# A change to a kernel

A Trainium2 kernel in raw Bass. Each change is traced through the code before it is run; then its result is given, and at the end why.

## The inputs

From the reference program:

~~~python
D_MODEL = 1024
BATCH = 1
SEQ = 512
DEPTH = 1
CHUNK = 64
MIX_WIDTH = D_MODEL
GM_WIDTH = MIX_WIDTH // 2
GM_BLOCK = 128
GM_GROUPS = 4
GM_CH = GM_WIDTH // GM_GROUPS
MLA_HEADS = 8
QK_NOPE = 64
QK_ROPE = 32
QK_DIM = QK_NOPE + QK_ROPE
V_DIM = 64
MLA_WIDTH = MLA_HEADS * V_DIM
Q_LORA = 384
KV_LORA = 256
ROPE_THETA = 10000.0
Q_BLOCK = 128
IN_COLS = 2 * GM_WIDTH + Q_LORA + KV_LORA + QK_ROPE
N_EXPERTS = 64
TOP_K = 8
N_GROUPS = 8
TOPK_GROUPS = 4
EXPERT_FF = 256
SHARED_FF = 256
ROUTED_SCALE = 2.5
EXPERT_BLOCK = 8
EPS = 1e-6
kernel_name = "hybrid_gmlp_mla_moe_adaln_trunk"
_drawn_inputs = setup_inputs
def setup_inputs(seed: int = 0) -> dict:
    key = jax.random.key(seed)
    ks = jax.random.split(key, 32)
    L, D = DEPTH, D_MODEL
    def nrm(k, shape, scale):
        return jax.random.normal(k, shape, dtype=jnp.float32) * scale
    def gain(k, shape):
        return 1.0 + 0.02 * jax.random.normal(k, shape, dtype=jnp.float32)
    offset = jax.random.randint(ks[2], (BATCH, 1), 0, 256, dtype=jnp.int32) * CHUNK
    positions = offset + jnp.arange(SEQ, dtype=jnp.int32)[None, :]
    return {
        "x": nrm(ks[0], (BATCH, SEQ, D), 1.0),
        "c": nrm(ks[1], (BATCH, D), 1.0),
        "positions": positions,
        "norm_mix_g": gain(ks[3], (L, D)),
        "norm_ffn_g": gain(ks[4], (L, D)),
        "w_ada": nrm(ks[5], (L, D, 6 * D), 0.5 * D ** -0.5),
        "b_ada": nrm(ks[6], (L, 6 * D), 0.02),
        "w_in": nrm(ks[7], (L, D, IN_COLS), D ** -0.5),
        "gm_ln_g": gain(ks[8], (L, GM_GROUPS, GM_CH)),
        "gm_ln_b": nrm(ks[9], (L, GM_GROUPS, GM_CH), 0.02),
        "gm_ws": nrm(ks[10], (L, GM_GROUPS, GM_BLOCK, GM_BLOCK), GM_BLOCK ** -0.5),
        "gm_bs": gain(ks[11], (L, GM_GROUPS, GM_BLOCK)),
        "q_a_g": gain(ks[12], (L, Q_LORA)),
        "w_q_up": nrm(ks[13], (L, Q_LORA, MLA_HEADS * QK_DIM), Q_LORA ** -0.5),
        "kv_a_g": gain(ks[14], (L, KV_LORA)),
        "w_kv_up": nrm(ks[15], (L, KV_LORA, MLA_HEADS * (QK_NOPE + V_DIM)), KV_LORA ** -0.5),
        "q_norm_g": gain(ks[16], (L, QK_DIM)),
        "k_norm_g": gain(ks[17], (L, QK_DIM)),
        "out_norm_g": gain(ks[18], (L, MIX_WIDTH)),
        "w_out": nrm(ks[19], (L, MIX_WIDTH, D), MIX_WIDTH ** -0.5),
        "w_router": nrm(ks[20], (L, D, N_EXPERTS), D ** -0.5),
        "router_bias": nrm(ks[21], (L, N_EXPERTS), 0.01),
        "w_exp_gate": nrm(ks[22], (L, N_EXPERTS, D, EXPERT_FF), D ** -0.5),
        "w_exp_up": nrm(ks[23], (L, N_EXPERTS, D, EXPERT_FF), D ** -0.5),
        "w_exp_down": nrm(ks[24], (L, N_EXPERTS, EXPERT_FF, D), EXPERT_FF ** -0.5),
        "w_sh_gate": nrm(ks[25], (L, D, SHARED_FF), D ** -0.5),
        "w_sh_up": nrm(ks[26], (L, D, SHARED_FF), D ** -0.5),
        "w_sh_down": nrm(ks[27], (L, SHARED_FF, D), SHARED_FF ** -0.5),
    }
def setup_inputs(seed=0):
    import zlib
    import numpy as np
    out = dict(_drawn_inputs(seed))
    spreads = {}
    factors = {'norm_mix_g': 4.232,
     'gm_ln_g': 27.906,
     'gm_ln_b': 32.392,
     'gm_bs': 23.117,
     'q_a_g': 8.0,
     'kv_a_g': 4.703,
     'q_norm_g': 5.923,
     'k_norm_g': 8.0,
     'out_norm_g': 3.948,
     'norm_ffn_g': 2.926}
    for name, (base, spread) in spreads.items():
        noise = np.random.default_rng([zlib.crc32(name.encode()), seed]).standard_normal(out[name].shape)
        drawn = base * np.exp(spread * noise) if base else spread * noise
        out[name] = __import__('jax').numpy.asarray(drawn.astype(out[name].dtype))
    for name, factor in factors.items():
        out[name] = (out[name] * factor).astype(out[name].dtype)
    return out
~~~

## The kernel

This version passes the check below. Parts that the changes do not touch are left out, as marked.

~~~python
from contextlib import ExitStack
import numpy as np
import concourse.bass as bass
from concourse import mybir
F32 = mybir.dt.float32
F32R = mybir.dt.float32r
I32 = mybir.dt.int32
ALU = mybir.AluOpType
ACT = mybir.ActivationFunctionType
AX = mybir.AxisListType
P = 128
KB = 1024
# ... lines 13 to 25 left out
def trunk_kernel(nc, a, out):
    S, D = a["x"].shape[1:]
    T = S // P
    C = D // P
    GW = a["gm_ln_g"].shape[1] * a["gm_ln_g"].shape[2]
    GG, GB = a["gm_ws"].shape[1:3]
    QL, KL = a["q_a_g"].shape[1], a["kv_a_g"].shape[1]
    QC, KC = QL // P, KL // P
    QD = a["q_norm_g"].shape[1]
    H = a["w_q_up"].shape[2] // QD
    KVD = a["w_kv_up"].shape[2] // H
    VD = (D - GW) // H
    NOPE = KVD - VD
    ROPE = QD - NOPE
    RH = ROPE // 2
    IN = a["w_in"].shape[2]
    LAT = IN - 2 * GW
    NE, _, FF = a["w_exp_gate"].shape[1:]
    FC = FF // P
    EG = NE // N_GROUPS
    BANK = 512
    ADA = a["w_ada"].shape[2] // BANK
    ADA_FIRST = 4
    HK = C // 2
# ... lines 50 to 55 left out
    with ExitStack() as ctx:
# ... lines 57 to 59 left out
        def at(name, kb, shape, dt=F32):
            return nc.alloc_sbuf_tensor_at(name, shape, dt, offset=base + int(kb * KB))
        def sem(name):
            return ctx.enter_context(nc.semaphore(name))
        bank = [ctx.enter_context(nc.psum_tensor(f"bank{i}", [P, BANK], F32)) for i in range(8)]
        x = at("x_sb", 0, [P, T, D])
        mod = at("mod_rows", 16, [P, 6, D])
        GATE1, SH2, G2, GATE2 = 2, 3, 4, 5
        w_u = at("w_u_sb", 40, [P, C, GW])
        w_v = at("w_v_sb", 56, [P, C, GW])
        w_lat = at("w_lat_sb", 72, [P, C, LAT])
        ada_w = [at(f"ada_w{i}", kb, [P, C, BANK]) for i, kb in enumerate((94, 110, 40))]
        h = at("h_sb", 126, [P, T, D])
        hT = at("hT", 143, [P, C, S])
# ... lines 74 to 80 stand in the diff
        w_q = at("w_q_sb", 126, [P, QC, H * QD])
        w_kv = at("w_kv_sb", 135, [P, KC, H * KVD])
        q = at("q_sb", 96, [P, T, H, QD])
# ... lines 84 to 103 stand in the diff
        PT_BANK, AV_BANK, SIDE = 3, 5, 7
        prob = [at(f"prob{i}", 175 + 2 * i, [P, S]) for i in range(NPB)]
        probT = [at(f"probT{i}", 181 + 2 * i, [P, S]) for i in range(NQB)]
        mixed = at("mixed", 126, [P, T, D])
        w_out = [at(f"w_out{i}", kb, [P, C // 2, D]) for i, kb in enumerate((40, 143))]
        w_out_high = [at(f"w_out_high{i}", kb, [P, C // 4, D], F32R) for i, kb in enumerate((96, 104, 112, 16))]
        w_out_low = [at(f"w_out_low{i}", kb, [P, C // 2, D], F32R) for i, kb in enumerate((40, 143))]
        mixT_high = at("mixT_high", 80, [P, C, S], F32R)
        mixT_low = at("mixT_low", 159, [P, C, S], F32R)
        h2 = at("h2_sb", 126, [P, T, D])
        h2T = at("h2T", 110, [P, C, S])
        w_r = at("w_r_sb", 72, [P, C, NE])
        xtmp = at("xtmp", 76, [P, D])
        shtmp = at("shtmp", 130, [P, D])
# ... lines 118 to 120 left out
        ws_d = at("ws_d", 175.5, [P, FC, D])
# ... lines 122 to 141 left out
        HC = C // 2
# ... lines 143 to 196 left out
        oss = small("oss", [P, T, 2])
# ... lines 198 to 200 left out
        ln_g = small("ln_g", [P, GW])
        ln_b = small("ln_b", [P, GW])
# ... lines 203 to 231 left out
        ld = {n: sem("ld_" + n) for n in ("x", "c", "pos", "gmix", "gffn", "small", "ws", "wlat", "wv", "wu", "wq", "wr", "wsh", "wsd")}
        ld_ada = [sem(f"ld_ada{i}") for i in range(3)]
        ld_first = [ld_ada[0], ld_ada[1], sem("ld_first2"), ld_ada[2], sem("ld_first3")]
        ld_wout = [sem("ld_wout0"), sem("ld_wout1")]
        (consts, dve_step, pool_step, silu_c, col_ok, col_mm, ada_dve, acc_ok, ada_mm, mod_ok, g1_ok,
         g2_ok, ss_ok, std_ok, h_ok, hT_tr, hT_raw, hT_ok, wsT_tr, wsT_ok, proj_mm, proj_ok) = (sem(n) for n in (
            "consts", "dve_step", "pool_step", "silu_c", "col_ok", "col_mm", "ada_dve", "acc_ok", "ada_mm",
            "mod_ok", "g1_ok", "g2_ok", "ss_ok", "std_ok", "h_ok", "hT_tr", "hT_raw", "hT_ok", "wsT_tr", "wsT_ok", "proj_mm", "proj_ok"))
        (stats_ok, vstats_ok, rstd_ok, latn_ok, latT_tr, latT_ok, v_ok, gate_mm, gate_ok, up_mm, up_ok, sq_ok,
         ssq_ok, qkstd_ok, ang_ok, trig_ok, qk_ok, qkT_tr, qkT_ok) = (sem(n) for n in (
            "stats_ok", "vstats_ok", "rstd_ok", "latn_ok", "latT_tr", "latT_ok", "v_ok", "gate_mm", "gate_ok",
            "up_mm", "up_ok", "sq_ok", "ssq_ok", "qkstd_ok", "ang_ok", "trig_ok", "qk_ok", "qkT_tr", "qkT_ok"))
        (s_mm, nmax_ok, exp_ok, pT_tr, pT_ok, av_mm, o_ok, mix_v, oss_ok, mix_ok, mixT_tr, out_mm,
         x1_ok, ss2_ok, h2_ok, st_h2, h2T_tr, h2T_ok, rt_mm, sco_ok, selm_ok, pos_mm, lmat_ok, list_mm,
         list_ok) = (sem(n) for n in (
            "s_mm", "nmax_ok", "exp_ok", "pT_tr", "pT_ok", "av_mm", "o_ok", "mix_v", "oss_ok", "mix_ok",
            "mixT_tr", "out_mm", "x1_ok", "ss2_ok", "h2_ok", "st_h2", "h2T_tr", "h2T_ok", "rt_mm",
            "sco_ok", "selm_ok", "pos_mm", "lmat_ok", "list_mm", "list_ok"))
        flip_set, key_ok, key_tr, found_ok, found_tr, foundT_ok, flip_mm, src_ok, wts_ok, st_w, w_ok = (sem(n) for n in (
# ... lines 251 to 256 stand in the diff
        gu_high_ok = [sem("gu_high0_ok"), sem("gu_high1_ok")]
        gu_low_ok = [sem("gu_low0_ok"), sem("gu_low1_ok")]
        (d_high_ok, d_low_ok, xe_high_ok, xe_low_ok, hwT_high_ok, hwT_low_ok, gu_mm0, st_y, bias_zero, wup_high_ok, wup_ok, latT_low_ok, wout_high_ok, wout_ok, mixT_high_ok, mixT_low_ok) = (sem(n) for n in (
            "d_high_ok", "d_low_ok", "xe_high_ok", "xe_low_ok", "hwT_high_ok", "hwT_low_ok", "gu_mm0", "st_y", "bias_zero", "wup_high_ok", "wup_ok", "latT_low_ok", "wout_high_ok", "wout_ok", "mixT_high_ok", "mixT_low_ok"))
        (oh_ok, idx_mm, idx_ok, xeT_tr, gu_mm, silu_ok, hw_ok, hwT_tr, d_mm,
         oute_ok, st_x, posx_ok) = (sem(n) for n in (
# ... lines 263 to 280 left out
        def wait(eng, s, value):
            if not isinstance(value, int) or value > 0:
                eng.wait_ge(s, value)
        apart_sem = {"sp": sem("sp_apart"), "pool": sem("pool_apart")}
# ... lines 285 to 302 left out
        def ada_buffer(j):
            n = j - ADA_FIRST
            return n % 3, 32 * (n // 3 + 1) + 16
        QK_EARLY = 8
# ... lines 307 to 316 stand in the diff
        w_ada_v = a["w_ada"][0].rearrange("(p c) n -> p c n", c=C)
        def bcast(ap, n):
            return ap.rearrange("l n -> (l n)").unsqueeze(0).to_broadcast([P, n])
        lat_cuts = [(n0, min(n0 + BANK, LAT)) for n0 in range(0, LAT, BANK)]
        NL = len(lat_cuts)
        V0 = T * NL
        U0 = V0 + T
        NI = T * H
        EXTRA0 = NE // 4
        HW = HC // 2
        SPLIT = (HC, HC - 1)
        ups = [(w_q_high[:], w_q_low[:], w_q[:])] + [(w_kv_high[c][:], w_kv_low[:, c], w_kv[:, c]) for c in range(KC)]
        block = ctx.enter_context(nc.Block())
        @block.sync
        def _(sp):
            sp.dma_start(cT[:], a["c"].rearrange("b (p c) -> p (b c)", c=C)).then_inc(ld["c"], 16)
            w_in_v = a["w_in"][0].rearrange("(p c) n -> p c n", c=C)
            for n in range(ADA_FIRST):
                s, k0 = divmod(n, 2)
                src = w_ada_v[:, k0 * HK:(k0 + 1) * HK, s * D:(s + 1) * D]
                if n < ADA_FIRST - 1:
                    sp.dma_start(first_w[n][:], src).then_inc(ld_first[n], 16)
                else:
                    for c in range(0, HK, 2):
                        sp.dma_start(first_w[n][:, c:c + 2], src[:, c:c + 2]).then_inc(ld_first[n + c // 2], 16)
                if n == 0:
                    sp.dma_start(x[:], x_dram).then_inc(ld["x"], 16)
            sp.dma_start(w_lat[:], w_in_v[:, :, 2 * GW:]).then_inc(ld["wlat"], 16)
            sp.wait_ge(bias_zero, 1)
            for j in range(ADA_FIRST, ADA):
                i, _ = ada_buffer(j)
                sp.wait_ge(ada_dve, (1, 2, 4)[i] if j < ADA_FIRST + 3 else j - 2)
                sp.dma_start(ada_w[i][:], w_ada_v[:, :, j * BANK:(j + 1) * BANK]).then_inc(ld_ada[i], 16)
                sp.dma_start(bias0[i][0:1, :], a["b_ada"][:, j * BANK:(j + 1) * BANK]).then_inc(ld_ada[i], 16)
                if j == ADA_FIRST + 2:
                    sp.dma_start(w_v[:], w_in_v[:, :, GW:2 * GW]).then_inc(ld["wv"], 16)
                if j == ADA_FIRST + 4:
                    sp.wait_ge(hT_tr, 2 * T)
                    sp.dma_start(w_q[:], a["w_q_up"][0].rearrange("(p c) n -> p c n", c=QC)).then_inc(ld["wq"], 16)
                    sp.dma_start(w_kv[:], a["w_kv_up"][0].rearrange("(p c) n -> p c n", c=KC)).then_inc(ld["wq"], 16)
            sp.wait_ge(ada_dve, ADA)
            sp.dma_start(w_u[:], w_in_v[:, :, 0:GW]).then_inc(ld["wu"], 16)
            w_out_v = a["w_out"][0].rearrange("(p c) n -> p c n", c=C)
            sp.wait_ge(qk_ok, T)
            sp.dma_start(gffn[:], bcast(a["norm_ffn_g"], D)).then_inc(ld["gffn"], 16)
            sp.wait_ge(proj_mm, U0 + T)
# ... lines 363 to 365 left out
            sp.dma_start(w_r[:], a["w_router"][0].rearrange("(p c) n -> p c n", c=C)).then_inc(ld["wr"], 16)
            for t in range(T - 1):
                sp.wait_ge(h2_ok, t + 1)
                sp.dma_start(h2_dram[t * P:(t + 1) * P, 0:D], h2[:, t]).then_inc(st_h2, 16)
            sp.wait_ge(out_mm, 2 * T)
            for dst, name in ((ws_g, "w_sh_gate"), (ws_u, "w_sh_up")):
                sp.dma_start(dst[:], a[name][0].rearrange("(p c) n -> p c n", c=C)).then_inc(ld["wsh"], 16)
            sp.wait_ge(h2_ok, T)
            sp.dma_start(h2_dram[(T - 1) * P:T * P, 0:D], h2[:, T - 1]).then_inc(st_h2, 16)
            sp.dma_start(ws_d[:], a["w_sh_down"][0].rearrange("(p c) n -> p c n", c=FC)).then_inc(ld["wsd"], 16)
            def load_gate_up(e, i, half):
                for m, w in enumerate(("w_exp_gate", "w_exp_up")):
                    src = a[w][0, bass.ds(e, 1)].rearrange("o (p c) n -> p (o c) n", c=C)[:, half * HC:(half + 1) * HC, :]
                    sp.dma_start(w_gu[half][i][:, m], src).then_inc(ld_gu[half][i], 16)
            def load_down(e, i):
                src = a["w_exp_down"][0, bass.ds(e, 1)].rearrange("o (p c) n -> p (o c) n", c=FC)
                for j in range(FC):
                    sp.dma_start(w_d[i][:, j], src[:, j]).then_inc(ld_d[i], 16)
            def down_step(E):
                wait(sp, d_mm, num(E, -3))
                apart(sp, "sp")
                load_down(num(E), E[1] % 4)
            def step(E):
# ... lines 389 to 393 left out
                for half in range(2):
                    wait(sp, (gu_mm0, gu_mm)[half], num(E, -3))
# ... lines 396 to 415 left out
        def _(pool):
# ... lines 417 to 430 left out
            pool.memset(bias0[0][:], 0.0)
            pool.memset(bias0[1][:], 0.0)
            pool.memset(bias0[2][:], 0.0).then_inc(bias_zero, 1)
            pool.wait_ge(ld["ws"], 16)
            pool.affine_select(out=ws_low[:], in_=ws_raw[:], compare_op=ALU.is_ge, fill=0.0, base=0, pattern=[[0, GG], [-1, GB]], channel_multiplier=1).then_inc(consts, 1)
            pool.wait_ge(qk_ok, T)
            for n, i in enumerate((3, 2, 0, 1)):
                if n % 2 == 0:
                    pool.wait_ge(ld_wout[i // 2], 16)
                if n == 1:
                    pool.wait_ge(qkT_tr, 4 * T)
                part_of = slice(i % 2 * (C // 4), (i % 2 + 1) * (C // 4))
                pool.tensor_copy(w_out_high[i][:], w_out[i // 2][:, part_of]).then_inc(wout_high_ok, 1)
                pool.wait_ge(wout_high_ok, n + 1)
                pool.tensor_tensor(w_out_low[i // 2][:, part_of], w_out[i // 2][:, part_of], w_out_high[i][:].bitcast(F32), ALU.subtract).then_inc(wout_ok, 1)
            pool.wait_ge(selm_ok, 1)
            pool.affine_select(out=flip[:], in_=ones[:], compare_op=ALU.is_equal, fill=0.0, base=1 - P, pattern=[[1, P]], channel_multiplier=1).then_inc(flip_set, 1)
            pool.iota(eblk[:, 0], pattern=[[0, 3], [1, NE]], base=0, channel_multiplier=0, allow_small_or_imprecise_dtypes=True)
            pool.iota(eblk[:, 1], pattern=[[P, 3], [0, NE]], base=P, channel_multiplier=0, allow_small_or_imprecise_dtypes=True).then_inc(pool_step, 1)
            pool.wait_ge(st_h2, 16 * T)
            last_row = pool.to_reg(S - 1)
            def gather(rows, i):
# ... lines 453 to 460 left out
            pool.dma_start(h2_dram.rearrange("(t p) d -> p t d", p=P)[:, :, D:D + NE], wts[:]).then_inc(st_w, 16)
# ... lines 462 to 468 left out
            for t in range(T):
                pool.wait_ge(sh_ok, t + 1)
# ... lines 471 to 491 left out
        def _(pe):
            def three_passes(dst, xh, xl, wh, wl, start, stop):
                pe.matmul(dst, xh, wh, start=start, stop=False)
                pe.matmul(dst, xh, wl, start=False, stop=False)
                return pe.matmul(dst, xl, wh, start=False, stop=stop)
# ... lines 497 to 502 left out
            def ada_sum(j):
                n = j - ADA_FIRST
                pe.wait_ge(acc_ok, n + 1)
                if n >= 2:
                    pe.wait_ge(mod_ok, n - 1)
# ... lines 508 to 517 left out
            def projection(i, t, w, n0, n1):
                if i >= 4:
                    pe.wait_ge(proj_ok, i - 3)
# ... lines 521 to 532 left out
            pe.wait_ge(ld["wlat"], 16)
# ... lines 534 to 545 left out
            pe.wait_ge(ld["wv"], 16)
            for t in range(T):
                projection(V0 + t, t, w_v, 0, GW)
                ada_sum(ADA_FIRST + T + t)
            pe.wait_ge(latn_ok, 1)
            pe.wait_ge(proj_ok, V0 + T)
            for c in range(QC + KC):
                for t in range(T):
                    src = lat[:, t, c:QL:QC] if c < QC else lat[:, t, QL + c - QC:QL + KL:KC]
                    last = pe.transpose(bank[2 + c][:, t * P:(t + 1) * P], src, ident[:])
                last.then_inc(latT_tr, 1)
            pe.wait_ge(wup_ok, 1 + KC)
            pe.wait_ge(latT_low_ok, QC + KC)
# ... lines 559 to 579 stand in the diff
                pe.wait_ge(qk_ok, t + 1)
                for hh in range(4):
                    last = pe.transpose(bank[head_bank(f)][0:QD, hh * P:(hh + 1) * P], (q, k)[s][:, t, half * 4 + hh, :], ident[:])
# ... lines 583 to 593 stand in the diff
            def scores(i):
                t, hd = divmod(i, H)
                if hd == 0:
                    pe.wait_ge(qkT_ok, 4 * t + 4)
                if i >= NSB:
                    pe.wait_ge(exp_ok, i - NSB + 1)
                pe.matmul(bank[i % NSB][:, 0:(t + 1) * P], qT[0:QD, hd, t * P:(t + 1) * P], kT[0:QD, hd, 0:(t + 1) * P], start=True, stop=True).then_inc(s_mm, 1)
            def prob_transposes(i):
                t, hd = divmod(i, H)
                pe.wait_ge(exp_ok, i + 1)
                if i == 0:
                    pe.wait_ge(qkT_ok, QK_EARLY)
                if i >= NTB:
                    pe.wait_ge(pT_ok, i - NTB + 1)
                for kb in range(t + 1):
                    last = pe.transpose(bank[PT_BANK + i % NTB][:, kb * P:(kb + 1) * P], prob[i % NPB][:, kb * P:(kb + 1) * P], ident[:])
                last.then_inc(pT_tr, 1)
# ... lines 611 to 618 stand in the diff
                    last = pe.matmul(bank[AV_BANK + t % 2][:, hd * VD:(hd + 1) * VD], probT[i % NQB][:, kb * P:(kb + 1) * P], vv[:, kb, hd, :], start=(kb == 0), stop=(kb == t))
                last.then_inc(av_mm, 1)
# ... lines 621 to 631 stand in the diff
                elif 0 <= g < GG:
                    if g == 0:
                        pe.wait_ge(qkT_ok, 4 * T)
                        pe.wait_ge(v_ok, T)
                    else:
                        pe.wait_ge(gate_ok, g)
                    gate(g)
            for i in range(NSB - 1):
                scores(i)
            prob_transposes(0)
            for i in range(NI):
                if i + NSB - 1 < NI:
                    scores(i + NSB - 1)
# ... lines 645 to 658 left out
            for t in range(T):
                tokens = slice(t * P, (t + 1) * P)
                for m in range(2):
                    i = 2 * t + m
                    cols = slice(m * BANK, (m + 1) * BANK)
# ... lines 664 to 678 left out
            pe.wait_ge(ld["wr"], 16)
# ... lines 680 to 699 left out
            def shared_down(t):
# ... lines 701 to 703 left out
                if t in (1, 3):
                    pe.wait_ge(sh_ok, t)
# ... lines 706 to 714 left out
            def rows_T(b, loads, n):
                pe.wait_ge(ld_xe[b], loads)
                wait(pe, xe_high_ok, times(n, 2))
                wait(pe, xe_low_ok, times(n, 2))
# ... lines 719 to 721 left out
            def gate_up(i, slot, n, before):
                pe.wait_ge(xe_low_ok, times(n, 2) + 2)
                wait(pe, hw_ok, before)
# ... lines 725 to 733 left out
            def hidden_T(i, n):
                pe.wait_ge(hw_ok, n + 1)
                wait(pe, hwT_low_ok, n)
# ... lines 737 to 739 left out
            def down(slot, n):
                pe.wait_ge(d_low_ok, n + 1)
                pe.wait_ge(hwT_low_ok, n + 1)
                wait(pe, oute_ok, n)
                for m in range(2):
                    cols = slice(m * BANK, (m + 1) * BANK)
# ... lines 746 to 752 left out
            pe.wait_ge(ld["wsh"], 32)
# ... lines 754 to 761 left out
            for t in range(T):
                for t2 in range(t + 1):
                    pe.matmul(bank[6][:, t * NE:(t + 1) * NE], tri[:] if t2 == t else ones[:], selm[:, t2, :], start=(t2 == 0), stop=(t2 == t))
            for t in range(T):
# ... lines 766 to 772 stand in the diff
            shared_down(1)
            pe.wait_ge(found_ok, 1)
            pe.transpose(bank[1][:, 0:P], found[:], ident[:]).then_inc(found_tr, 1)
            pe.wait_ge(foundT_ok, 1)
# ... lines 777 to 785 left out
            pe.wait_ge(sh_ok, 2)
# ... lines 787 to 791 left out
            pe.wait_ge(sh_ok, T)
# ... lines 793 to 810 left out
        def _(act):
            act.dma_start(posi[:], a["positions"].rearrange("b (t p) -> p (b t)", p=P), allow_slow_non_contiguous=True).then_inc(ld["pos"], 16)
            act.dma_start(gmix_col[:], a["norm_mix_g"].rearrange("l (p c) -> p (l c)", c=C)).then_inc(ld["gmix"], 16)
            for s in range(2):
                act.dma_start(b_col[s][:], a["b_ada"][:, s * D:(s + 1) * D].rearrange("l (p c) -> p (l c)", c=C)).then_inc(ld["gmix"], 16)
            act.wait_ge(ld["c"], 16)
            act.activation(cact[:], cT[:], ACT.Silu).then_inc(silu_c, 1)
            def copy_mod(j):
                act.wait_ge(ada_mm, j - ADA_FIRST + 1)
                act.copy(mod[:, j // 2, j % 2 * BANK:(j % 2 + 1) * BANK], bank[j % 2][:]).then_inc(mod_ok, 1)
            act.wait_ge(ld["x"], 16)
# ... lines 822 to 826 left out
            act.activation(ss[:], ss[:], ACT.Sqrt, bias=epsc[:], scale=1.0 / D).then_inc(std_ok, 1)
# ... lines 828 to 830 left out
            def hT_copy(t):
                for half in range(2):
                    act.wait_ge(hT_tr, 2 * t + half + 1)
                    act.copy(hT[:, half * 4:half * 4 + 4, t * P:(t + 1) * P], bank[4 + (2 * t + half) % 4][:].rearrange("p (c n) -> p c n", c=4)).then_inc(hT_raw, 1)
# ... lines 835 to 845 left out
            def load_smalls():
                act.dma_start(ws_raw[:], a["gm_ws"].rearrange("l g t s -> t (l g) s")).then_inc(ld["ws"], 16)
# ... lines 848 to 859 left out
                for dst, src in smalls:
                    act.dma_start(dst, src, allow_slow_non_contiguous=True).then_inc(ld["small"], 16)
            for t in range(T):
                for m, (n0, n1) in enumerate(lat_cuts):
                    i = t * NL + m
                    act.wait_ge(proj_mm, i + 1)
                    act.copy(lat[:, t, n0:n1], bank[2 + i % 4][:, 0:n1 - n0]).then_inc(proj_ok, 1)
# ... lines 867 to 879 left out
            act.wait_ge(ld["wq"], 32)
            act.wait_ge(proj_mm, V0)
            for high, _, whole in ups:
                act.copy(high, whole).then_inc(wup_high_ok, 1)
            def gelu(dst, i, t):
                act.wait_ge(proj_mm, i + 1)
                act.activation(dst[:, t, :], bank[2 + i % 4][:, 0:GW], ACT.Gelu).then_inc(proj_ok, 1)
            for t in range(T):
                gelu(v, V0 + t, t)
                copy_mod(ADA_FIRST + T + t)
            for c in range(QC + KC):
                act.wait_ge(latT_tr, c + 1)
                gain = qa_g[:, c:c + 1] if c < QC else kva_g[:, c - QC:c - QC + 1]
                if c == 0:
                    act.wait_ge(ld["small"], 16 * NSMALL)
                    act.wait_ge(ada_dve, ADA)
                act.activation(latT_high[:, c, :], bank[2 + c][:], ACT.Copy, scale=gain).then_inc(latT_ok, 1)
            act.wait_ge(vstats_ok, 1)
            act.activation(lnmv[:, :, 1], lnmv[:, :, 1], ACT.Sqrt, bias=epsc[:]).then_inc(std_ok, 1)
            HH = H // 2
            def up_copies(t, s):
                for m in (2 * s, 2 * s + 1):
# ... lines 902 to 910 stand in the diff
                if t:
                    act.wait_ge(ssq_ok, 2 * (t - 1) + s + 1)
                act.wait_ge(up_ok, 4 * t + 2 * s + 2)
                act.activation(sq[s][:], q[:, t] if s == 0 else k[:, t, :, 0:NOPE], ACT.Square).then_inc(sq_ok, 1)
            def qk_std(t):
# ... lines 916 to 936 stand in the diff
                t, hd = divmod(i, H)
                act.wait_ge(nmax_ok, i + 1)
                if i >= NPB:
                    act.wait_ge(pT_tr, i - NPB + 1)
                act.activation(prob[i % NPB][:, 0:(t + 1) * P], bank[i % NSB][:, 0:(t + 1) * P], ACT.Exp, bias=nmax[:, t, hd:hd + 1],
                               accum_out=den[:, t, hd:hd + 1]).then_inc(exp_ok, 1)
            def prob_copy(i):
                t, hd = divmod(i, H)
                act.wait_ge(pT_tr, i + 1)
                if i >= NQB:
                    act.wait_ge(av_mm, i - NQB + 1)
                act.copy(probT[i % NQB][:, 0:(t + 1) * P], bank[PT_BANK + i % NTB][:, 0:(t + 1) * P]).then_inc(pT_ok, 1)
# ... lines 949 to 955 stand in the diff
                    act.wait_ge(proj_mm, U0 + T)
# ... lines 957 to 969 stand in the diff
                last = act.activation(mixed[:, t, GW:D], mixed[:, t, GW:D], ACT.Copy, scale=oss[:, t, 1:2])
            last.then_inc(mix_ok, 1)
            for c in range(C):
                act.wait_ge(mixT_tr, c + 1)
                act.activation(mixT_high[:, c, :], bank[c % 6][:], ACT.Copy, scale=on_g[:, c:c + 1]).then_inc(mixT_high_ok, 1)
            def std2(t):
                act.wait_ge(ss2_ok, t + 1)
                act.activation(ss[:, t:t + 1], ss[:, t:t + 1], ACT.Sqrt, bias=epsc[:], scale=1.0 / D).then_inc(std_ok, 1)
            for t in range(T - 1):
                std2(t)
            for t in range(T):
                if t == 1:
                    std2(T - 1)
                for half in range(2):
                    i = 2 * t + half
                    act.wait_ge(h2T_tr, i + 1)
                    act.copy(h2T[:, half * 4:half * 4 + 4, t * P:(t + 1) * P], bank[4 + i % 2][:].rearrange("p (c n) -> p c n", c=4)).then_inc(h2T_ok, 1)
# ... lines 987 to 993 left out
            def shared_hT_copy(t):
# ... lines 995 to 997 left out
                act.copy(hwT[:], bank[7][:, 0:FC * P].rearrange("p (j n) -> p j n", j=FC)).then_inc(shT_ok, 1)
            def gate_up_high(half, i, loads, n):
                act.wait_ge(ld_gu[half][i], loads)
                wait(act, (gu_mm0, gu_mm)[half], n)
                for m in range(2):
                    act.copy(gu_high[half][:, m, 0:SPLIT[half]], w_gu[half][i][:, m, 0:SPLIT[half]]).then_inc(gu_high_ok[half], 1)
            def down_high(i, loads, n):
                act.wait_ge(ld_d[i], loads)
                wait(act, d_mm, n)
                for m in range(2):
                    act.copy(d_high[:, m], w_d[i][:, m]).then_inc(d_high_ok, 1)
            def row_weights(E):
                b = E[1] % 4
                act.wait_ge(ld_xe[b], times(fours(E), 16))
                act.copy(slots[b][:, 1:2], xe[b][:, bass.ds(num(E, D), 1)]).then_inc(w_ok, 1)
            def rows_high(i, n):
                act.wait_ge(xeT_tr, n + 1)
                for m in range(2):
                    rows = bank[m][:].rearrange("p (c n) -> p c n", c=HC)
                    n0, n1 = m * HC, m * HC + SPLIT[m]
                    if SPLIT[m] < HC:
                        act.copy(xeT_raw[i][:, n1:(m + 1) * HC, :], rows[:, SPLIT[m]:HC])
                    act.copy(xeT_high[i][:, n0:n1, :], rows[:, 0:SPLIT[m]]).then_inc(xe_high_ok, 1)
            def silu(i, n, free):
                act.wait_ge(gu_mm, n + 1)
                wait(act, hw_ok, free)
                act.activation(sgate[i][:], bank[2 + i][:, 0:FF], ACT.Silu).then_inc(silu_ok, 1)
            def hidden_high(n):
                act.wait_ge(hwT_tr, n + 1)
                wait(act, d_mm, n)
                act.copy(hwT_high[:], bank[7][:, 0:FC * P].rearrange("p (j n) -> p j n", j=FC)).then_inc(hwT_high_ok, 1)
# ... lines 1029 to 1083 left out
        def _(dve):
            steps = [0]
            def link(ins):
                steps[0] += 1
                ins.then_inc(dve_step, 1)
                dve.wait_ge(dve_step, steps[0])
# ... lines 1090 to 1110 left out
            dve.wait_ge(ld["pos"], 16)
# ... lines 1112 to 1125 left out
            dve.wait_ge(ld["gmix"], 48)
# ... lines 1127 to 1130 left out
            dve.scalar_tensor_tensor(g1_col[:], g1_col[:], 1.0, gmix_col[:], ALU.add, ALU.mult).then_inc(g1_ok, 1)
            dve.wait_ge(g1_ok, 1)
            dve.wait_ge(hT_raw, 2 * T)
            for c in range(C):
                dve.tensor_scalar(hT[:, c, :], hT[:, c, :], g1_col[:, c:c + 1], sh1_col[:, c:c + 1], ALU.mult, ALU.add).then_inc(hT_ok, 1)
# ... lines 1136 to 1150 left out
            def lat_sums(t):
                dve.wait_ge(proj_ok, NL * (t + 1))
# ... lines 1153 to 1159 left out
            for t in range(T):
                ada_block(ADA_FIRST + 1 + t)
                lat_sums(t)
                if t == 2:
                    dve.wait_ge(wsT_tr, 1)
                    dve.tensor_copy(ws_raw[:], bank[6][:].rearrange("p (g n) -> p g n", g=GG)).then_inc(wsT_ok, 1)
# ... lines 1166 to 1172 left out
            for c in range(QC + KC):
                dve.wait_ge(latT_ok, c + 1)
                gain = qa_g[:, c:c + 1] if c < QC else kva_g[:, c - QC:c - QC + 1]
                dve.scalar_tensor_tensor(latT_low[c][:], bank[2 + c][:], gain, latT_high[:, c, :].bitcast(F32), ALU.mult, ALU.subtract).then_inc(latT_low_ok, 1)
            for t in range(T):
                dve.wait_ge(proj_ok, V0 + t + 1)
# ... lines 1179 to 1186 left out
            dve.wait_ge(ld["small"], 16 * NSMALL)
            def layer_norm(t):
                for g in range(GG):
                    s = t * GG + g
                    last = dve.tensor_scalar(v[:, t, g * P:(g + 1) * P], v[:, t, g * P:(g + 1) * P], lnmv[:, s, 0:1], lnmv[:, s, 1:2], ALU.subtract, ALU.mult)
                link(last)
                link(dve.tensor_tensor(v[:, t, :], v[:, t, :], ln_g[:], ALU.mult))
                dve.tensor_tensor(v[:, t, :], v[:, t, :], ln_b[:], ALU.add).then_inc(v_ok, 1)
            dve.wait_ge(trig_ok, 2)
            dve.wait_ge(proj_ok, T * NL)
# ... lines 1197 to 1214 left out
            def qk_norm(t):
# ... lines 1216 to 1219 left out
                dve.tensor_tensor(k[:, t, :, 0:NOPE], k[:, t, :, 0:NOPE], k_rstd.to_broadcast([P, H, NOPE]), ALU.mult)
                link(dve.tensor_tensor(q[:, t], q[:, t], qn_g[:].unsqueeze(1).to_broadcast([P, H, QD]), ALU.mult))
                z1, z2 = q[:, t, :, NOPE:NOPE + RH], q[:, t, :, NOPE + RH:QD]
                cb = cos[:, t, :].unsqueeze(1).to_broadcast([P, H, RH])
                sb_ = sin[:, t, :].unsqueeze(1).to_broadcast([P, H, RH])
# ... lines 1225 to 1227 left out
                dve.tensor_tensor(k[:, t, :, NOPE:QD], kr[:, t, :].unsqueeze(1).to_broadcast([P, H, ROPE]), k_rstd.to_broadcast([P, H, ROPE]), ALU.mult)
                link(dve.tensor_tensor(rt[3][:], z2, cb, ALU.mult))
                dve.tensor_tensor(z1, rt[0][:], rt[1][:], ALU.subtract)
                link(dve.tensor_tensor(z2, rt[2][:], rt[3][:], ALU.add))
# ... lines 1232 to 1239 stand in the diff
                    dve.wait_ge(proj_ok, U0 + T)
# ... lines 1241 to 1250 stand in the diff
                link(dve.memset(bank[i % NSB][0:CHUNK, t * P + CHUNK:(t + 1) * P], NEG))
                dve.tensor_reduce(nmax[:, t, hd:hd + 1], bank[i % NSB][:, 0:(t + 1) * P], AX.X, ALU.max, negate=True).then_inc(nmax_ok, 1)
            def outputs(t):
                dve.wait_ge(av_mm, (t + 1) * H)
# ... lines 1255 to 1277 stand in the diff
                if i % H == 3 and i > H:
                    outputs(i // H - 1)
            outputs(T - 1)
            dve.wait_ge(std_ok, STD_OUT)
            dve.reciprocal(oss[:], oss[:]).then_inc(rstd_ok, 1)
            dve.wait_ge(rstd_ok, RSTD_OUT)
            for t in range(T):
                last = dve.tensor_scalar(mixed[:, t, 0:GW], mixed[:, t, 0:GW], oss[:, t, 0:1], None, ALU.mult)
# ... lines 1286 to 1290 left out
            def residual(t):
                for m in range(2):
                    i = 2 * t + m
                    cols = slice(m * BANK, (m + 1) * BANK)
                    dve.wait_ge(out_mm, i + 1)
                    dve.tensor_tensor(xtmp[:, cols], bank[i % 4][:], mod[:, GATE1, cols], ALU.mult).then_inc(x1_ok, 1)
# ... lines 1297 to 1299 left out
            def norm2(t):
# ... lines 1301 to 1303 left out
                dve.tensor_tensor(h2[:, t], h2[:, t], mod[:, SH2], ALU.add).then_inc(h2_ok, 1)
# ... lines 1305 to 1345 left out
                dve.wait_ge(ssilu_ok, t + 1)
                if t >= 2:
                    dve.wait_ge(shT_tr, t - 1)
                dve.tensor_tensor(hw[t % 2][:], bank[4 + t % 2][:, FF:2 * FF], sgate[t % 2][:], ALU.mult).then_inc(shw_ok, 1)
# ... lines 1350 to 1358 stand in the diff
                dve.tensor_tensor(onehot[:], slots.to_broadcast([P, T, P]), iota_b, ALU.is_equal).then_inc(oh_ok, 1)
            def index_rows(n):
                dve.wait_ge(idx_mm, n + 1)
                dve.tensor_scalar(src_x[:], bank[6][:, 0:1], BIG, None, ALU.add)
# ... lines 1363 to 1376 left out
            def rows_low(i, n):
                for m in range(2):
                    dve.wait_ge(xe_high_ok, times(n, 2) + (m + 1))
                    n0, n1 = m * HC, m * HC + SPLIT[m]
                    lowered(xeT_low[i][:, n0:n1, :], bank[m][:, 0:SPLIT[m] * P].rearrange("p (c n) -> p c n", c=SPLIT[m]), xeT_high[i][:, n0:n1, :]).then_inc(xe_low_ok, 1)
            def hidden(j, i, n):
                dve.wait_ge(silu_ok, n + 1)
                wait(dve, hwT_tr, n + (-1))
                dve.scalar_tensor_tensor(hw[i][:], bank[2 + i][:, FF:2 * FF], slots[j][:, 1:2], sgate[i][:], ALU.mult, ALU.mult).then_inc(hw_ok, 1)
            def hidden_low(n):
                wait(dve, d_mm, n)
                dve.wait_ge(hwT_high_ok, n + 1)
                lowered(hwT_low[:], bank[7][:, 0:FC * P].rearrange("p (j n) -> p j n", j=FC), hwT_high[:]).then_inc(hwT_low_ok, 1)
            def out_copy(i, n, stores):
                dve.wait_ge(d_mm, n + 1)
                wait(dve, st_y, stores)
                for m in range(2):
                    cols = slice(m * BANK, (m + 1) * BANK)
# ... lines 1395 to 1510 left out
~~~

## The check

Each version is built for the chip and then run in the instruction-level simulator with its race detector on. The run must end, and the outputs must be finite and agree with the reference within bounds. A version can fail by a data race, a semaphore race, a deadlock, NaN or inf, wrong values, a read of memory that it has not written, or a refusal by the build. The simulator fills memory that was never written with NaN and refuses most reads of bytes that still belong to an earlier tile. The race detector takes semaphore waits and drains, with what follows from them, as order. Queue order serves between TensorE's matmuls and transposes, except in the row-tile case below; on another engine it does not order a compute instruction's write after an earlier compute instruction's read, whatever the distance. It also counts as data races, when nothing orders them, two engines on one PSUM bank and 32-partition quadrant, reads included; two matmuls from different row tiles of one tiling mode into one bank and quadrant; and two Pool instructions in which different Q7 cores both read or both write the same 16 partitions, the cores being counted from each operand's start partition. A wait on an engine's compute instruction covers its earlier compute instructions. Most reads of SBUF or PSUM bytes last written under another tensor's name are refused, padding included.

## Change 1, to the kernel above

~~~diff
--- before.py
+++ after.py
@@ -74,7 +74,7 @@
         first_w = [at(f"first_w{i}", kb, [P, HK, D]) for i, kb in enumerate((94, 110, 167, 40))]
         acc_sh1 = at("acc_sh1", 159, [P, D])
         acc_g1 = at("acc_g1", 28, [P, D])
-        bias0 = [at(f"bias0_{i}", kb, [P, BANK]) for i, kb in enumerate((163, 165, 16))]
+        bias0 = [at(f"bias0_{i}", kb, [P, BANK]) for i, kb in enumerate((19.5, 21.5, 16))]
         u = at("u_sb", 159, [P, T, GW])
         v = at("v_sb", 167, [P, T, GW])
         lat = at("lat_sb", 175, [P, T, LAT])
@@ -84,20 +84,20 @@
         k = at("k_sb", 108, [P, T, H, QD])
         sq = [at("sq_q", 120, [P, H, QD]), at("sq_k", 123, [P, H, NOPE])]
         rt = [at(f"rope_t{i}", 16 + i / 2, [P, H, RH]) for i in range(4)]
-        kg = at("kg", 19.5, [P, T, ROPE])
-        kr = at("kr", 20, [P, T, ROPE])
-        krt = [at(f"kr_t{i}", 20.5 + i / 4, [P, T, RH]) for i in range(4)]
-        ksq = at("ksq", 21.5, [P, T, ROPE])
-        kbias = at("kbias", 22, [P, T])
+        kg = at("kg", 18, [P, T, ROPE])
+        kr = at("kr", 18.5, [P, T, ROPE])
+        krt = [at(f"kr_t{i}", 19 + i / 4, [P, T, RH]) for i in range(4)]
+        ksq = at("ksq", 20, [P, T, ROPE])
+        kbias = at("kbias", 20.5, [P, T])
         vv = at("vv_sb", 72, [P, T, H, VD])
         qT = at("qT", 80, [P, H, S])
         kT = at("kT", 56, [P, H, S])
         w_q_high = at("w_q_high", 80, [P, QC, H * QD], F32R)
         w_q_low = at("w_q_low", 126, [P, QC, H * QD], F32R)
-        w_kv_high = [at(f"w_kv_high{i}", kb, [P, H * KVD], F32R) for i, kb in enumerate((159, 89))]
+        w_kv_high = [at(f"w_kv_high{i}", kb, [P, H * KVD], F32R) for i, kb in enumerate((163, 89))]
         w_kv_low = at("w_kv_low", 135, [P, KC, H * KVD], F32R)
         latT_high = at("latT_high", 56, [P, QC + KC, S], F32R)
-        latT_low = [at(f"latT_low{i}", kb, [P, S], F32R) for i, kb in enumerate((66, 68, 70, 163, 165))]
+        latT_low = [at(f"latT_low{i}", kb, [P, S], F32R) for i, kb in enumerate((66, 68, 70, 21, 93))]
         assert (QC, KC) == (3, 2)
         NPB, NQB = 3, 2
         NSB, NTB = 3, 2
@@ -251,6 +251,7 @@
             "flip_set", "key_ok", "key_tr", "found_ok", "found_tr", "foundT_ok", "flip_mm", "src_ok", "wts_ok", "st_w", "w_ok"))
         (sgu_mm, ssilu_ok, shw_ok, shT_tr, shT_ok, sd_mm, sh_ok) = (sem(n) for n in (
             "sgu_mm", "ssilu_ok", "shw_ok", "shT_tr", "shT_ok", "sd_mm", "sh_ok"))
+        wsd_ok = sem("wsd_ok")
         ld_gu = [[sem(f"ld_gu{half}_{i}") for i in range(4)] for half in range(2)]
         ld_d = [sem(f"ld_d{i}") for i in range(4)]
         ld_xe = [sem(f"ld_xe{i}") for i in range(4)]
@@ -307,10 +308,11 @@
         def head_bank(f):
             return (PT_BANK, PT_BANK + 1, SIDE)[f % 3] if f < QK_EARLY else SIDE
         def heads_of(i):
-            return i + 5 if i >= 5 else {1: 8, 3: 9}.get(i)
+            return i + 6 if i >= 4 else {1: 8, 3: 9}.get(i)
         def values_of(i):
-            return {0: 1, 2: 2, 4: 3}.get(i)
-        GATE_AT = 11
+            return {0: 2, 2: 3}.get(i)
+        GATE_AT = 10
+        UP_BANKS = 7
         def shared_banks(t):
             return ((3, 2), (3, 2), (4, 5), (4, 5))[t]
         x_dram = a["x"].rearrange("b (t p) d -> p (b t) d", p=P)
@@ -559,21 +561,27 @@
             pe.wait_ge(mod_ok, ADA - ADA_FIRST)
             pe.wait_ge(wsT_ok, 1)
             HQ, HV = H // 2 * QD, H // 2 * KVD
-            for t in range(T):
+            def up_projection(t):
                 for m in range(4):
                     i = 4 * t + m
-                    if i >= 8:
-                        pe.wait_ge(up_ok, i - 7)
+                    if i >= UP_BANKS:
+                        pe.wait_ge(up_ok, i - UP_BANKS + 1)
                     c0, cn, n0, n1 = (0, QC, m * HQ, (m + 1) * HQ) if m < 2 else (QC, KC, (m - 2) * HV, (m - 1) * HV)
                     tokens = slice(t * P, (t + 1) * P)
                     for c in range(cn):
                         wh, wl = (w_q_high[:, c, n0:n1], w_q_low[:, c, n0:n1]) if m < 2 else (w_kv_high[c][:, n0:n1], w_kv_low[:, c, n0:n1])
-                        last = three_passes(bank[i % 8][:, 0:n1 - n0], latT_high[:, c0 + c, tokens], latT_low[c0 + c][:, tokens], wh, wl, c == 0, c == cn - 1)
+                        last = three_passes(bank[i % UP_BANKS][:, 0:n1 - n0], latT_high[:, c0 + c, tokens], latT_low[c0 + c][:, tokens], wh, wl, c == 0, c == cn - 1)
                     last.then_inc(up_mm, 1)
-            def u_projection(t, b):
+            def u_projection(t):
                 for c in range(C):
-                    last = pe.matmul(bank[b][:, 0:GW], hT[:, c, t * P:(t + 1) * P], w_u[:, c, :], start=(c == 0), stop=(c == C - 1))
+                    last = pe.matmul(bank[SIDE][:, 0:GW], hT[:, c, t * P:(t + 1) * P], w_u[:, c, :], start=(c == 0), stop=(c == C - 1))
                 last.then_inc(proj_mm, 1)
+            up_projection(0)
+            up_projection(1)
+            pe.wait_ge(ld["wu"], 16)
+            u_projection(0)
+            up_projection(2)
+            up_projection(3)
             def head_transposes(f):
                 t, r = divmod(f, 4)
                 s, half = divmod(r, 2)
@@ -583,11 +591,12 @@
                 last.then_inc(qkT_tr, 1)
             def gate(g):
                 pe.matmul(bank[SIDE][:], ws_raw[:, g, :], v[:, :, g * P:(g + 1) * P], start=True, stop=True).then_inc(gate_mm, 1)
-            pe.wait_ge(ld["wu"], 16)
-            pe.wait_ge(up_ok, 4 * T - 1)
-            u_projection(0, AV_BANK + 1)
+            pe.wait_ge(proj_ok, U0 + 1)
+            u_projection(1)
             pe.wait_ge(up_ok, 4 * T)
             for f in range(QK_EARLY):
+                if f == 2:
+                    pe.wait_ge(proj_ok, U0 + 2)
                 if f >= 3:
                     pe.wait_ge(qkT_ok, f - 2)
                 head_transposes(f)
@@ -611,8 +620,6 @@
             def weighted_values(i):
                 t, hd = divmod(i, H)
                 pe.wait_ge(pT_ok, i + 1)
-                if i == H:
-                    pe.wait_ge(proj_ok, U0 + 1)
                 if hd == 0 and t >= 2:
                     pe.wait_ge(o_ok, t - 1)
                 for kb in range(t + 1):
@@ -621,11 +628,11 @@
             def beside_head(i):
                 t, f, g = values_of(i), heads_of(i), i - GATE_AT
                 if t is not None:
-                    pe.wait_ge(qkT_ok, QK_EARLY + t - 1)
-                    u_projection(t, SIDE)
+                    pe.wait_ge(qkT_ok, QK_EARLY + t - 2)
+                    u_projection(t)
                 elif f is not None and f < 4 * T:
-                    if f < QK_EARLY + 3:
-                        pe.wait_ge(proj_ok, U0 + f - QK_EARLY + 2)
+                    if f < QK_EARLY + 2:
+                        pe.wait_ge(proj_ok, U0 + f - QK_EARLY + 3)
                     else:
                         pe.wait_ge(qkT_ok, f)
                     head_transposes(f)
@@ -766,7 +773,7 @@
                 last = pe.matmul(bank[6][:, T * NE:(T + 1) * NE], ones[:], selm[:, t, :], start=(t == 0), stop=(t == T - 1))
             last.then_inc(pos_mm, 1)
             shared_hT(0)
-            pe.wait_ge(ld["wsd"], 16)
+            pe.wait_ge(wsd_ok, FC)
             shared_down(0)
             shared_gu(2)
             shared_hT(1)
@@ -902,9 +909,9 @@
                     i = 4 * t + m
                     act.wait_ge(up_mm, i + 1)
                     if s == 0:
-                        act.copy(q[:, t, m * HH:(m + 1) * HH, :], bank[i % 8][:, 0:HH * QD].rearrange("p (h d) -> p h d", h=HH)).then_inc(up_ok, 1)
+                        act.copy(q[:, t, m * HH:(m + 1) * HH, :], bank[i % UP_BANKS][:, 0:HH * QD].rearrange("p (h d) -> p h d", h=HH)).then_inc(up_ok, 1)
                     else:
-                        src = bank[i % 8][:].rearrange("p (h d) -> p h d", h=HH)
+                        src = bank[i % UP_BANKS][:].rearrange("p (h d) -> p h d", h=HH)
                         act.copy(k[:, t, (m - 2) * HH:(m - 1) * HH, 0:NOPE], src[:, :, 0:NOPE])
                         act.copy(vv[:, t, (m - 2) * HH:(m - 1) * HH, :], src[:, :, NOPE:KVD]).then_inc(up_ok, 1)
             def squares(t, s):
@@ -916,21 +923,26 @@
                 act.wait_ge(ssq_ok, 2 * t + 2)
                 act.activation(qkss[:, 0, t, :], qkss[:, 0, t, :], ACT.Sqrt, bias=epsc[:], scale=1.0 / QD)
                 act.activation(qkss[:, 1, t, :], qkss[:, 1, t, :], ACT.Sqrt, bias=kbias[:, t:t + 1], scale=1.0 / QD).then_inc(qkstd_ok, 1)
-            for t in range(T):
-                for s in range(2):
-                    up_copies(t, s)
-                    squares(t, s)
-                qk_std(t)
-            def u_copy(t, b):
+            def u_copy(t):
                 act.wait_ge(proj_mm, U0 + t + 1)
-                act.copy(u[:, t, :], bank[b][:, 0:GW]).then_inc(proj_ok, 1)
+                act.copy(u[:, t, :], bank[SIDE][:, 0:GW]).then_inc(proj_ok, 1)
+            act.wait_ge(g1_ok, 1)
+            for t in range(T):
+                up_copies(t, 0)
+                if t:
+                    qk_std(t - 1)
+                squares(t, 0)
+                up_copies(t, 1)
+                squares(t, 1)
+                if t == 1:
+                    u_copy(0)
+            qk_std(T - 1)
+            u_copy(1)
             def head_copy(f):
                 t, r = divmod(f, 4)
                 s, half = divmod(r, 2)
                 act.wait_ge(qkT_tr, f + 1)
                 act.copy((qT, kT)[s][0:QD, half * 4:half * 4 + 4, t * P:(t + 1) * P], bank[head_bank(f)][0:QD, :].rearrange("p (h n) -> p h n", h=4)).then_inc(qkT_ok, 1)
-            act.wait_ge(g1_ok, 1)
-            u_copy(0, AV_BANK + 1)
             for f in range(QK_EARLY):
                 head_copy(f)
             def exponential(i):
@@ -949,7 +961,7 @@
             def beside_head(i):
                 t, f = values_of(i), heads_of(i)
                 if t is not None and t < T - 1:
-                    u_copy(t, SIDE)
+                    u_copy(t)
                 elif t is not None:
                     act.wait_ge(proj_ok, U0 + T - 1)
                     act.activation(u[:, 0:T - 1, :], u[:, 0:T - 1, :], ACT.Gelu)
@@ -957,13 +969,25 @@
                     act.activation(u[:, T - 1, :], bank[SIDE][:, 0:GW], ACT.Gelu).then_inc(proj_ok, 1)
                 elif f is not None and f < 4 * T:
                     head_copy(f)
+            def squares_of(t, s, before):
+                wait(act, oss_ok, before)
+                if s == 0:
+                    act.wait_ge(gate_ok, GG)
+                else:
+                    act.wait_ge(o_ok, t + 1)
+                act.activation((ln_g, ln_b)[s][:], mixed[:, t, s * GW:(s + 1) * GW], ACT.Square, accum_out=oss[:, t, s:s + 1]).then_inc(oss_ok, 1)
             exponential(0)
             for i in range(NI):
                 if i + 1 < NI:
                     exponential(i + 1)
                 prob_copy(i)
                 beside_head(i)
-            act.wait_ge(oss_ok, 1)
+                if 16 <= i < 16 + T:
+                    squares_of(i - 16, 0, i - 15)
+                if i > H and i % H == 5:
+                    squares_of(i // H - 1, 1, 0 if i < 16 else T + i // H - 1)
+            squares_of(T - 1, 1, 2 * T - 1)
+            act.wait_ge(oss_ok, 2 * T)
             act.activation(oss[:], oss[:], ACT.Sqrt, bias=epsc[:], scale=1.0 / GW).then_inc(std_ok, 1)
             act.wait_ge(rstd_ok, RSTD_OUT)
             for t in range(T):
@@ -1232,8 +1256,6 @@
                 dve.engine_nop().then_inc(qk_ok, 1)
             for t in range(T):
                 qk_sums(t)
-                if t < 2:
-                    layer_norm(t)
                 qk_norm(t)
             def gated(g):
                 if g == 0:
@@ -1241,10 +1263,6 @@
                 dve.wait_ge(gate_mm, g + 1)
                 dve.scalar_tensor_tensor(mixed[:, :, g * P:(g + 1) * P], bank[SIDE][:].rearrange("p (t n) -> p t n", t=T), bsT[:, g:g + 1],
                                          u[:, :, g * P:(g + 1) * P], ALU.add, ALU.mult).then_inc(gate_ok, 1)
-            def gated_squares(t):
-                if t == 0:
-                    dve.wait_ge(gate_ok, GG)
-                link(dve.tensor_tensor_reduce(ln_g[:], mixed[:, t, 0:GW], mixed[:, t, 0:GW], 1.0, 0.0, ALU.mult, ALU.add, oss[:, t, 0:1]))
             def row_max(i):
                 t, hd = divmod(i, H)
                 dve.wait_ge(s_mm, i + 1)
@@ -1255,23 +1273,13 @@
                 link(dve.reciprocal(den[:, t, :], den[:, t, :]))
                 dve.tensor_tensor(mixed[:, t, GW:D].rearrange("p (h d) -> p h d", h=H), bank[AV_BANK + t % 2][:].rearrange("p (h d) -> p h d", h=H),
                                   den[:, t, :].unsqueeze(2).to_broadcast([P, H, VD]), ALU.mult).then_inc(o_ok, 1)
-                dve.wait_ge(o_ok, t + 1)
-                last = dve.tensor_tensor_reduce(ln_b[:], mixed[:, t, GW:D], mixed[:, t, GW:D], 1.0, 0.0, ALU.mult, ALU.add, oss[:, t, 1:2])
-                if t < T - 1:
-                    link(last)
-                else:
-                    last.then_inc(oss_ok, 1)
-            dve.wait_ge(v_ok, 2)
             for i in range(NI):
                 row_max(i)
-                if i in (1, 2):
-                    layer_norm(i + 1)
-                g, t = i - GATE_AT - (NSB - 1), i - GATE_AT - (NSB - 1) - GG
-                if 0 <= g < GG:
-                    gated(g)
-                elif 0 <= t < T:
-                    gated_squares(t)
-                if i == 22:
+                if i < T:
+                    layer_norm(i)
+                if 0 <= i - GATE_AT - (NSB - 1) < GG:
+                    gated(i - GATE_AT - (NSB - 1))
+                if i == T:
                     dve.wait_ge(ld["gffn"], 16)
                     dve.wait_ge(mod_ok, ADA - ADA_FIRST)
                     dve.scalar_tensor_tensor(mod[:, G2], mod[:, G2], 1.0, gffn[:], ALU.add, ALU.mult).then_inc(g2_ok, 1)
@@ -1350,9 +1358,9 @@
             def shared_out(t):
                 dve.wait_ge(sd_mm, t + 1)
                 for m in range(2):
-                    last = dve.tensor_tensor(shtmp[:, m * BANK:(m + 1) * BANK], bank[shared_banks(t)[m]][:], mod[:, GATE2, m * BANK:(m + 1) * BANK], ALU.mult)
-                link(last)
-                dve.tensor_tensor(x[:, t], x[:, t], shtmp[:], ALU.add).then_inc(sh_ok, 1)
+                    cols = slice(m * BANK, (m + 1) * BANK)
+                    last = dve.tensor_tensor(x[:, t, cols], bank[shared_banks(t)[m]][:], x[:, t, cols], ALU.add)
+                last.then_inc(sh_ok, 1)
                 dve.wait_ge(sh_ok, t + 1)
             iota_b = iota[:].unsqueeze(1).to_broadcast([P, T, P])
             def one_hot(slots):
~~~

### Trace

1. The hunks in order, without judgement.
 - `bias0` goes to 19.5, 21.5 and 16 KiB. `kg`, `kr`, `krt`, `ksq`, `kbias` go to 18..20.5. `w_kv_high0` goes to 163, `latT_low[3]` to 21 and `latT_low[4]` to 93.
 - A new semaphore `wsd_ok` is created.
 - `heads_of`, `values_of`, `GATE_AT` = 10 and `UP_BANKS` = 7 change.
 - PE: `up_projection` cycles banks 0-6. `u_projection` always uses bank 7 and is issued earlier. The waits on `proj_ok` and `qkT_ok` are renumbered.
 - PE: `pe.wait_ge(ld["wsd"], 16)` becomes `pe.wait_ge(wsd_ok, FC)`.
 - ACT: the up copies use the new banks, `qk_std` and `u_copy` are reordered, and `squares_of` takes over the squares into `oss`.
 - DVE: `gated_squares` and the squares in `outputs` go. `layer_norm` moves into the head loop, and `g2` moves to i = 4.
 - DVE: `shared_out` drops `mod[:, GATE2]` and `shtmp`.

2. SBUF moves near 16-24 KiB. `bias0` holds 2 KiB each at 19.5-21.5, 21.5-23.5 and 16-18, disjoint. `copy_mod` writes row j//2 for j >= 4, so from 24 KiB up. Does `latT_low[3]` (21-23) overwrite a `bias0` still in use? DVE writes it after `latT_ok`. ACT gave that after `act.wait_ge(ada_dve, ADA)`, and `ada_sum` of the last block (4 + 4 + 3 = 11) precedes `latT_tr` on PE. The ada block bodies are left out, but those counts cover them. `kg` ends at 18.5, `kr` at 19, `krt` at 20, `ksq` at 20.5 and `kbias` starts there, clear of 21. `w_out_high[3]` at 16-24 is written after `qk_ok` reaches T, past every up projection.

3. Other moves. `latT_low[4]` at 93-95 sits after `w_lat` (72 + 21 = 93) and `w_kv_high[1]` (89-93). It overlaps `ada_w[0]` from 94, whose last use is covered by the same `ada_dve` wait. `w_kv_high0` at 163-167 lies under `u[:, 2:4]` (u is 159-167). `u_copy(0)` and `u_copy(1)` write 159-163, over `acc_sh1`, after `act.wait_ge(g1_ok, 1)`. Tokens 2 and 3 are written in the head loop, after `pe.wait_ge(up_ok, 4 * T)`. No overlap is left live.

4. Up projection banks. i = 0..6 fill banks 0-6. i = 7 reuses bank 0 after `up_ok` >= 1, i = 8 bank 1 after 2, and i = 15 bank 1 after 9. Each is the previous copy. `u_projection(0)` is in bank 7, outside the cycle. `u_projection(1)` waits `proj_ok` U0+1. Could ACT and PE block each other? ACT issues `u_copy(0)` after t = 1, needing `up_mm` 8 and `proj_mm` U0+1. PE issues both before i = 8 or soon after, and i = 8 needs only `up_ok` 2. No cycle.

5. `qk_std(t-1)` now follows `up_copies(t, 0)`. DVE's `qk_norm(t-1)` waits for it, while ACT's up copies wait only on PE. `squares(t, 0)` waits `ssq_ok` 2(t-1)+1, already implied by `qk_std(t-1)`'s 2t. It progresses.

6. Head loop on bank 7. Early f = 2 and f = 5 use bank 7; f = 2 waits `proj_ok` U0+2. At i = 0, `u_projection(2)` waits `qkT_ok` 8; i = 1 gives f = 8 after U0+3; i = 2 gives `u_projection(3)` after `qkT_ok` 9; i = 3 gives f = 9 after U0+4; i = 4..9 give f = 10..15. `scores(16)` is issued at i = 14 and needs `qkT_ok` 12, met by f = 11 at i = 5. The gates are at i = 10..13 and DVE's `gated` at 12..15, each after its `gate_mm`. `v_ok` reaches 4 through `layer_norm(0..3)` at i = 0..3. This holds.

7. `squares_of` counts. At i = 13, (0,1) with before 0 gives `oss_ok` 1. i = 16..19 wait 1, 2, 3, 4 and end at 5. i = 21 waits 4+2-1 = 5, i = 29 waits 6, and the last waits 7, ending at 8. `act.wait_ge(oss_ok, 2 * T)` is 8. The scratch `ln_g` is written after `gate_ok` 4. `ln_b` is first written after `o_ok` 1, from DVE's `outputs(0)` at i = 11, later than all `layer_norm` reads. The order closes on those waits.

8. The PE line `pe.wait_ge(wsd_ok, FC)`. FF = 256, so FC = 2. Who increments `wsd_ok`? The name is created by this change at `wsd_ok = sem("wsd_ok")`, so an unchanged, left-out line of the earlier version cannot name it. Going through every added line, `then_inc` appears with `up_mm`, `proj_mm`, `up_ok`, `proj_ok`, `oss_ok` and `sh_ok`, never with `wsd_ok`. The SP load of `ws_d` still says `.then_inc(ld["wsd"], 16)`. Could a hunk be missing between the printed ones? The header offsets run +1, +2, +8, ..., +24, +22, +18, +8 and each agrees with its hunk's line counts, the last hunk being -1350/+1358. Nothing is unaccounted for up to there, and no later hunk follows. The semaphore stays at 0 and the wait needs 2.

9. Consequences. PE stops after `shared_hT(0)`, before `shared_down(0)`. `sd_mm` never reaches 1, so DVE stops in `shared_out(0)` at `dve.wait_ge(sd_mm, t + 1)`. `sh_ok` stays at 0 and Pool cannot pass `pool.wait_ge(sh_ok, t + 1)`. No engine has another source for these. The Trainium skill's hang page names an unsatisfiable semaphore wait as a cause of a hang.

10. Behind the hang, `shared_out` adds the bank without `mod[:, GATE2]`, and no added line multiplies `ws_d` by that gate. The shared expert's output would have the wrong scale. That is never reached, as it needs `sd_mm`.

11. Ranking: the stop in step 8 is certain on every schedule. The value fault lies behind it. The moved buffers and banks, met earlier, closed in steps 2 to 7. The forecast is a hang at PE's wait on `wsd_ok`.

Verdict before the run: it deadlocks (chance of passing: 2 in 100).

### Result

The version deadlocked.

~~~text
DeadlockException: Deadlock detected!
simulate(): machine quiescent with 15 timeline(s) still parked — deadlock:
  The program has branches, so an instruction said to be still to come may never run.
  Core 0: PE is stuck at I-2380 (EventSemaphore, just before kernel.py:715): wsd_ok (Sem205) is 0 and must be >= 2. Nothing found on this core adds to it.
  Core 0: ACT is stuck at I-3813 (EventSemaphore, just before kernel.py:1017): sgu_mm (S
~~~

## Trying a fix

Steps 8 and 10 found it: PE is stuck because `wsd_ok` (Sem205) is 0, needs 2, and nothing adds to it. The message is cut at ACT's `sgu_mm`. The repair supplies the missing producer, which scales `ws_d` by GATE2 and signals FC times; Pool can do both.

~~~diff
--- before.py
+++ after.py
@@ -450,4 +450,8 @@
             pool.iota(eblk[:, 0], pattern=[[0, 3], [1, NE]], base=0, channel_multiplier=0, allow_small_or_imprecise_dtypes=True)
             pool.iota(eblk[:, 1], pattern=[[P, 3], [0, NE]], base=P, channel_multiplier=0, allow_small_or_imprecise_dtypes=True).then_inc(pool_step, 1)
+            pool.wait_ge(ld["wsd"], 16)
+            pool.wait_ge(mod_ok, ADA - ADA_FIRST)
+            for j in range(FC):
+                pool.tensor_tensor(ws_d[:, j], ws_d[:, j], mod[:, GATE2], ALU.mult).then_inc(wsd_ok, 1)
             pool.wait_ge(st_h2, 16 * T)
             last_row = pool.to_reg(S - 1)
~~~

Two Pool products raise `wsd_ok` to 2 and restore the gate column by column, since the down product's output columns follow those of `ws_d`. SP's load needs nothing that Pool issues later, so no cycle appears. Both operands start at partition 0 and the two slices are disjoint. The remaining risk is a second fault behind the hang, in the moved buffers or in left-out users of those bytes; passing is likely. Chance of passing: 83 in 100.

The patched version passed the check.

The run bears out the missing producer: with Pool's two increments the program ends with outputs within bounds (the patched version was not run on a chip). The patch cures the fault and gives up no printed line of the change. The separate `mod_ok` wait was not tested alone. The claim about output columns rests on left-out matmuls in `shared_down`. DVE could make the products instead (not run), if it does so after its last `norm2`, whose `h2_ok` SP's load of `ws_d` waits for, and before its first wait on anything that PE issues past the `wsd_ok` wait; the order of DVE's calls there is left out.

## Why change 1 failed

A wait for a count above 0 is satisfiable only if instructions that can run before it passes raise its semaphore to that count. The Trainium skill's page on debugging hangs lists unsatisfiable semaphore waits as a cause. Before the change PE waited on `ld["wsd"]`, which SP's own load of `ws_d` raises to 16, and the gate was applied afterwards, in `shared_out`.

A bare increment would have left the shared output ungated (not run).

A chip would hang too: the PE wait has no source there either.

The trace in hindsight. The forecast was right and for the right cause. Step 8 decided it, by looking for an increment in every added line and recounting FC. Step 9's chain to DVE and Pool is not in the printed part of the message; the printed waits keep both from getting further, but left-out lines may stop either one earlier. Step 10's missing gate is real in the failing code, where the hang hid it; the patched version applies the gate to `ws_d`. Step 2 leaned on left-out ada block bodies.

One statement is false. Step 8: "Going through every added line, `then_inc` appears with `up_mm`, `proj_mm`, `up_ok`, `proj_ok`, `oss_ok` and `sh_ok`": the added lines carry `then_inc` only with `up_ok`, `proj_ok`, `oss_ok` and `sh_ok`; in the diff `up_mm` and `proj_mm` are incremented only on context lines.

To carry over. When a change swaps a wait onto a newly created semaphore, find the instructions that increment it and count to the awaited value; also check that work taken out of one place, here the multiplication by the gate, reappears in another.
